# A change to a kernel

A Trainium2 kernel in raw Bass. Each change is traced through the code before it is run; then its result is given, and at the end why.

## The inputs

From the reference program:

~~~python
D_MODEL = 1024
BATCH = 1
SEQ = 512
DEPTH = 2
ATT_HEADS = 8
ATT_KV_HEADS = 2
HEAD_DIM = 64
IDX_HEADS = 8
IDX_DIM = 64
TOPK_MAX = 256
Q_BLOCK = 128
ROPE_THETA = 10000.0
RWKV_HEADS = 4
RWKV_HEAD = 64
RWKV_DECAY_LORA = 32
RWKV_A_LORA = 32
RWKV_MV_LORA = 32
RWKV_GATE_LORA = 64
RWKV_GN_EPS = 64e-5
GDN_HEADS = 4
GDN_HEAD = 64
GDN_CONV = 4
GDN_CHUNK = 64
D_FF = 2816
NORM_EPS = 1e-6
ATT_W = ATT_HEADS * HEAD_DIM
KV_W = ATT_KV_HEADS * HEAD_DIM
RWKV_W = RWKV_HEADS * RWKV_HEAD
GDN_W = GDN_HEADS * GDN_HEAD
MIX_W = ATT_W + RWKV_W + GDN_W
ATT_SPLITS = (ATT_W, KV_W, KV_W, IDX_HEADS * IDX_DIM, IDX_DIM, IDX_HEADS)
RWKV_SPLITS = (RWKV_W, RWKV_W, RWKV_W, RWKV_DECAY_LORA, RWKV_A_LORA, RWKV_GATE_LORA)
GDN_SPLITS = (GDN_W, GDN_W, GDN_W, GDN_W, GDN_HEADS, GDN_HEADS)
RWKV_IN = sum(RWKV_SPLITS)
GROUP_SPLITS = (sum(ATT_SPLITS), RWKV_IN, sum(GDN_SPLITS))
IN_W = sum(GROUP_SPLITS)
GRID_W = 64
CTX_LEN = 256
N_EVEN = (DEPTH + 1) // 2
N_ODD = DEPTH // 2
def setup_inputs(seed=0):
    out = dict(first_inputs(seed))
    for name, value in second_inputs(seed + 1).items():
        if name != "x":
            out[name + "_2"] = value
    return out
def setup_inputs(seed=0):
    import zlib
    import numpy as np
    out = dict(_drawn_inputs(seed))
    spreads = {}
    factors = {'att_q_norm': 8.0,
     'att_k_norm': 8.0,
     'rwkv_a0': 3.08,
     'rwkv_gn_w': 5.625,
     'rwkv_gn_b': 5.206,
     'rwkv_v0': 8.0,
     'rwkv_v_down': 7.233,
     'rwkv_v_up': 7.099,
     'gdn_o_norm': 4.679,
     'ctx_2': 6.401,
     'ada_b_2': 2.751,
     'norm1_g_2': 2.783,
     'norm2_g_2': 4.311,
     'q_norm_g_2': 8.0,
     'kv_norm_g_2': 8.0,
     'q_gain_2': 8.0,
     'k_gain_2': 8.0}
    for name, (base, spread) in spreads.items():
        noise = np.random.default_rng([zlib.crc32(name.encode()), seed]).standard_normal(out[name].shape)
        drawn = base * np.exp(spread * noise) if base else spread * noise
        out[name] = __import__('jax').numpy.asarray(drawn.astype(out[name].dtype))
    for name, factor in factors.items():
        out[name] = (out[name] * factor).astype(out[name].dtype)
    return out
~~~

## The kernel

This version passes the check below. Parts that the changes do not touch are left out, as marked.

~~~python
from contextlib import ExitStack
import numpy as np
import concourse.bass as bass
from concourse import mybir
P = 128
T = 512
D = 1024
KD = D // P
FF = 2816
NF = FF // P
DEPTH = 2
TB = T // P
CTX = 256
TK = T + CTX
HD = 64
QKD = 96
NORM_EPS = 1e-6
RING = 4
FFN_ORDER = (7, 4, 5, 6, 0, 1, 2, 3)
TILE = 1024
# ... lines 21 to 26 left out
ATT_TILES = 12
# ... lines 28 to 34 left out
BASE = {}
N_TILES = 0
for _name, _n in PHASES:
    BASE[_name] = N_TILES
# ... lines 39 to 41 left out
ADA_PER_FFN = ADA_TILES // 4
# ... lines 43 to 57 left out
CONSTS = [("ident", P), ("ones", P), ("ones_head", P), ("rot", P), ("cos", T), ("sin", T), ("strict", P), ("incl", P),
          ("causal_neg", P), ("decay_neg", P), ("sel_pair", 2 * P), ("sel_head", 4 * P), ("eps", 4), ("levels", N_LEVELS * P)]
CONSTS_2 = [("rot2", P), ("cos2", T), ("sin2", T)]
CONST_AT = {}
# ... lines 62 to 70 left out
EPS_NORM, EPS_L2, EPS_GN, EPS_ONE = range(4)
GN_EPS = 64e-5
# ... lines 73 to 78 left out
def build_program(nc, io, out):
# ... lines 80 to 82 left out
    with ExitStack() as ctx:
        def sb(name, shape, dt=F32):
            return ctx.enter_context(nc.sbuf_tensor(name, shape, dt))
        S = {}
        def sem(*names):
            for name in names:
                S[name] = ctx.enter_context(nc.semaphore(name))
# ... lines 90 to 93 left out
        w_hi = sb("w_hi", [P, RING, TILE], F32R)
        sil = sb("sil", [P, 2, T])
        sq = sb("sq", [P, 2, T])
        squares = (sq[:, 0, :], sq[:, 1, :], sil[:, 0, :], sil[:, 1, :])
        rtok = sb("rtok", [P, TB])
# ... lines 99 to 107 left out
        with nc.sbuf_tensor("w_raw", [P, RING, TILE], F32) as w_raw:
            pass
        w_lo = sb("w_lo", [P, RING, TILE], F32R)
        with nc.sbuf_tensor("core_mem", [P, 16, T], F32) as core_mem:
            pass
        h_hi = sb("h_hi", [P, KD, T], F32R)
        h_lo = sb("h_lo", [P, KD, T], F32R)
        with ExitStack() as ffn_scope:
            a_hi = ffn_scope.enter_context(nc.sbuf_tensor("a_hi", [P, NF, T], F32R))
            a_lo = ffn_scope.enter_context(nc.sbuf_tensor("a_lo", [P, NF, T], F32R))
            ada_raw = ffn_scope.enter_context(nc.sbuf_tensor("ada_raw", [P, 2, TILE], F32))
        with ExitStack() as mla_scope:
            def rounded(name, shape):
                return mla_scope.enter_context(nc.sbuf_tensor(name, shape, F32R))
# ... lines 122 to 128 left out
        mem = sb("mem", [P, 48, T])
        ps = ctx.enter_context(nc.psum_tensor("ps", [P, 8, T], F32))
        def const(name, lo=0, n=P):
            return consts[:, CONST_AT[name] + lo:CONST_AT[name] + lo + n]
        def param(name, c=0, n=1):
            return params[:, PARAM_AT[name] + c:PARAM_AT[name] + c + n]
# ... lines 135 to 139 left out
        def eps(which):
            return const("eps", which, 1)
# ... lines 142 to 145 left out
        U_KI, U_QI, U_K, U_Q, U_V, U_MISC = 0, 2, 6, 7, 1, 11
        U_Z, U_Y = 27, 29
        def att_unit(m):
            return {1: U_MISC, 11: U_V}.get(m, m)
# ... lines 150 to 172 left out
        HALF = T // 2
# ... lines 174 to 190 left out
        INDEX_PAIRS = [(n, c) for n in (3, 2, 1) for c in range(4)]
        FIRST_INDEX_TILE = 6
        def index_pair(tile):
# ... lines 194 to 199 stand in the diff
            return core_mem[:, S_P + i, :] if i < 2 else sq[:, i - 2, :]
        N_PAIRS = len(ITEMS) // 2
# ... lines 202 to 233 left out
        x_loaded = [ctx.enter_context(nc.semaphore(f"x_loaded{s}")) for s in range(2)]
        w_loaded = [ctx.enter_context(nc.semaphore(f"w_loaded{s}")) for s in range(RING)]
# ... lines 236 to 241 stand in the diff
        sem("proj_out", "rot_ready", "roped", "head_sq", "head_sum", "head_std", "head_inv", "head_spread", "head_done")
        sem("wi_ready", "v_ready", "v_out", "index_ready", "relu_ready", "score_added", "bonus_taken")
        sem("s_ready", "max_ready", "p_ready", "p_turned", "pt_out", "pv_done", "o_taken", "ot_ready", "y_att_out")
        sem("shifted", "lora_in", "lora_ready", "gates_ready", "decay_in", "decay_ready", "kk_in", "vf_moved", "vd_ready", "vd_out",
            "vu_ready", "v_gate", "bonus_in", "bonus_sum", "rwkv_ready", "turned", "turned_out")
        sem("conv_ready", "conv_act", "sp_in", "sp_exp", "sp_ln", "g_ready", "beta_ready", "g_turned", "g_taken", "spread_ready", "spread_taken", "eg_ready", "dt_ready",
            "kd_ready", "gdn_ready")
        sem("gram_ready", "gram_taken", "small_ready", "diagonal_ready", "diagonal_spread", "t1_ready", "t1_out", "dx_ready", "merged16", "merged32", "merged64", "a_gram_ready", "a_gram_out",
            "r_ready", "r_out", "u_ready", "u_out", "y_ready", "y_out", "s_next", "s_out")
        sem("mean_ready", "centred")
        sem("ctx_loaded", "consts2_loaded", "ctx_sq", "ctx_sum", "ctx_std", "ctx_f", "ctx_hi", "ctx_ready", "ctx_out",
# ... lines 253 to 255 left out
        block = ctx.enter_context(nc.Block())
        @block.sync
        def _(sp):
            first, last = 2 * P, CONST_AT["eps"]
            half = KD // 2
            x_t = io["x_t"].rearrange("(k p) t -> p k t", p=P)
            sp.dma_start(x[:, 0:half, :], x_t[:, 0:half, :]).then_inc(x_loaded[0], 16)
            sp.dma_start(consts[:, 0:first], io["consts"][:, 0:first]).then_inc(S["basics_loaded"], 16)
# ... lines 264 to 266 left out
            sp.dma_start(x[:, half:, :], x_t[:, half:, :]).then_inc(x_loaded[1], 16)
            for s in range(RING):
                sp.dma_start(w_raw[:, s, :], io["tiles"][s]).then_inc(w_loaded[s], 16)
            sp.dma_start(consts[:, first:last], io["consts"][:, first:last]).then_inc(S["consts_loaded"], 16)
# ... lines 271 to 274 left out
            with sp.Fori(1, stream_tiles // RING) as i:
                for s in range(RING):
                    sp.wait_ge(S["w_used"], RING * i + (s + 1 - RING))
                    sp.dma_start(w_raw[:, s, :], io["tiles"][RING * i + s]).then_inc(w_loaded[s], 16)
            sp.wait_ge(S["x_ready"], KD * sum(n.startswith("ffn") or n.endswith("_out") or "mix_out" in n for n in run))
# ... lines 280 to 283 left out
        def _(pool):
            with pool.Fori(0, stream_tiles // RING) as i:
                for s in range(RING):
                    pool.wait_ge(S["w_hi_ready"], RING * i + (s + 1))
                    nc.gpsimd.tensor_tensor(w_lo[:, s, :], w_raw[:, s, :], w_hi[:, s, :].bitcast(F32),
                                            ALU.subtract).then_inc(S["w_lo_ready"], 1)
        @block.scalar
        def _(act):
            seen = {}
            def due(name, n=1):
                seen[name] = seen.get(name, 0) + n
                return seen[name]
            def link(ins):
                ins.then_inc(S["act_order"], 1)
                act.wait_ge(S["act_order"], due("act_order"))
            def round_tile(t, i=None, step=RING):
                if i is None and t >= stream_tiles:
                    return
                turn = t // RING + 1
                act.wait_ge(w_loaded[t % RING], 16 * turn if i is None else 16 * i + 16 * turn)
                nc.scalar.activation(w_hi[:, t % RING, :], w_raw[:, t % RING, :], ACT.Copy).then_inc(S["w_hi_ready"], 1)
            def square_x(n, k, updates):
                if updates:
                    act.wait_ge(S["x_ready"], KD * (updates - 1) + n + 1)
                else:
                    act.wait_ge(x_loaded[k // (KD // 2)], 16)
# ... lines 310 to 315 stand in the diff
                    if not updates and 3 <= n < 5:
                        round_tile(n - 3)
                if between:
                    between()
                act.wait_ge(S["ss_ready"], seen["sq_slot"])
                nc.scalar.activation(rtok[:, :], ps[:, 7, 0:TB], ACT.Sqrt, scale=1.0 / D, bias=eps(EPS_NORM)).then_inc(S["std_ready"], 1)
# ... lines 322 to 347 stand in the diff
                        loaded = due("cond_loaded", 16)
                    load_ada(ADA_PER_FFN * n)
# ... lines 350 to 367 stand in the diff
                down = base + 2 * NF
                for t in range(down, down + 2):
                    round_tile(t + 4)
                with act.Fori(0, 2) as i:
                    for r in range(RING):
                        round_tile(down + 6 + r, i)
                for t in range(down + 10, down + 13):
                    round_tile(t + 4)
                if n < 2 * DEPTH + 1:
                    if n < 4:
# ... lines 378 to 384 stand in the diff
            act.wait_ge(S["basics_loaded"], 48)
            seen["late_tiles"] = range(2, RING)
            def head_roots(bank, chunks, scale, which_eps):
                act.wait_ge(S["head_sum"], due("head_sum"))
                n = 2 * TB * chunks
# ... lines 390 to 396 stand in the diff
                    for x in range(2):
                        i = due("relu") - 1
                        act.wait_ge(S["index_ready"], i + 1)
                        if i >= 2:
                            act.wait_ge(S["score_added"], i - 1)
# ... lines 402 to 409 stand in the diff
                        nc.scalar.activation(mem[:, 33 + m - U_K, :], mem[:, m, :], ACT.Square).then_inc(S["head_sq"], 1)
                    if index_pair(m) is not None:
                        index_relus(index_pair(m))
                base = BASE[f"rec_in{l}"]
                for m in range(REC_TILES):
# ... lines 415 to 419 left out
                    act.wait_ge(S["w_used"], base + m + 1)
                    nc.scalar.activation(rec_out(m), ps[:, m % 2, :], ACT.Copy).then_inc(S["proj_out"], 1)
                    if m == 0:
                        act.wait_ge(S["v_ready"], l + 1)
                        nc.scalar.activation(mem[:, 45, :], ps[:, 7, :], ACT.Copy).then_inc(S["v_out"], 1)
# ... lines 425 to 532 left out
            def core_step(l, n):
# ... lines 534 to 555 left out
                if n:
                    act.wait_ge(S["u_ready"], b)
                    nc.scalar.activation(C_U, ps[:, 0, :], ACT.Copy).then_inc(S["u_out"], 1)
                if n < TB:
                    for g in range(2):
                        act.wait_ge(S["dx_ready"], merge_turn(b, 6, g) + 1)
                        inv_t = heads(inv_t_units(n)[:, g, :])
                        nc.scalar.activation(inv_t[0:HD, :, HD:P], ps[0:HD, 4 + g, HALF:T].rearrange("p (h t) -> p h t", h=4), ACT.Copy).then_inc(S["merged64"], 1)
                if n + 1 < TB:
                    spread_diagonal(l, n + 1)
                if n:
                    act.wait_ge(S["y_ready"], b)
                    at = (n - 1) * P
                    by_pair = lambda first: ps[:, first:first + 5:4, 0:P]
                    nc.scalar.activation(rw[:, 0:2, 1 + at:1 + at + P], by_pair(2), ACT.Copy)
                    nc.scalar.activation(mem[:, 37:39, blk(n - 1)], by_pair(3), ACT.Copy).then_inc(S["y_out"], 1)
            def post(l, updates):
# ... lines 573 to 576 left out
                round_h((0, 1))
                head_roots(4, 2, 1.0 / HD, EPS_NORM)
                round_h((2, 3))
# ... lines 580 to 586 stand in the diff
                    act.wait_ge(S["x_ready"], KD * updates)
                    act.dma_start(ctx_x, io["ctx_t"].rearrange("(k p) t -> p k t", p=P)).then_inc(S["ctx_loaded"], 16)
                norm_x(order, updates, load_ctx, lambda k: ada_col(0, 0, k))
                act.wait_ge(S["ctx_loaded"], 16)
                nc.scalar.activation(ctx_sq, ctx_x, ACT.Square).then_inc(S["ctx_sq"], 1)
                for m in range(6):
                    if m == 2:
                        act.wait_ge(S["ctx_sum"], 1)
                        nc.scalar.activation(mem2[:, CTX_STD, 0:CTX], ps[:, 6, 0:CTX], ACT.Sqrt, scale=1.0 / D, bias=eps(EPS_NORM)).then_inc(S["ctx_std"], 1)
                        act.wait_ge(S["ctx_f"], 1)
                        nc.scalar.activation(hc_hi[:, :, :], ctx_x, ACT.Copy).then_inc(S["ctx_hi"], 1)
                    act.wait_ge(S["w_used"], base + m + 1)
                    bank = ps[:, m % 2, :]
                    out = cq[:, m, :] if m < 3 else ckv[:, m - 3, 0:T] if m < 5 else kpe[:, 0:T]
                    nc.scalar.activation(out, bank, ACT.Copy).then_inc(S["proj_out"], 1)
                    if m >= 3:
                        out = ckv[:, m - 3, T:TK] if m < 5 else kpe[:, T:TK]
                        nc.scalar.activation(out, ps[:, 2 + m % 2, 0:CTX], ACT.Copy).then_inc(S["ctx_out"], 1)
                    round_tile(base + m + 4)
                act.wait_ge(S["proj_out"], due("proj_out", 6))
# ... lines 607 to 609 left out
                def conv_tile(m):
                    act.wait_ge(S["w_used"], base + m + 1)
                    j, part = (m - 6) // 3, (m - 6) % 3
                    if part == 0:
                        if j >= 2:
                            act.wait_ge(S["u_taken"], j - 1)
                        nc.scalar.activation(mem2[:, j % 2, :], ps[:, 0, :], ACT.Copy).then_inc(S["c_out"], 1)
# ... lines 617 to 620 left out
                nc.scalar.activation(head_tok[:, TB:TB + KB], ps[:, 4, TB:TB + KB], ACT.Sqrt, scale=1.0 / 256, bias=eps(EPS_NORM)).then_inc(S["lat_std"], 1)
# ... lines 622 to 670 left out
                scale = float(QKD ** -0.5)
# ... lines 672 to 702 left out
            updates, order = 0, range(KD)
            for name in run:
                l = int(name[-1]) if name[-1].isdigit() else None
                if name.startswith("ffn"):
                    ffn(l, order, updates, (lambda k: ada_col(l - 4, 3, k)) if l >= 4 else None)
                    updates, order = updates + 1, FFN_ORDER
# ... lines 709 to 712 left out
                if name.startswith("mix_out"):
                    recurrences(l, updates)
                    updates, order = updates + 1, range(KD)
                if name == "mla_out":
                    mla(order, updates)
                    updates, order = updates + 1, range(KD)
                if name == "fourier_out":
                    fourier(order, updates)
                    updates, order = updates + 1, range(KD)
        @block.vector
        def _(dve):
            seen = {}
            def due(name, n=1):
                seen[name] = seen.get(name, 0) + n
                return seen[name]
            def link(ins):
                ins.then_inc(S["dve_order"], 1)
                dve.wait_ge(S["dve_order"], due("dve_order"))
            def split_h(chunks, make, shift=None):
                todo, before = None, seen.get("h_hi_ready", 0)
                for n, k in enumerate(list(chunks) + [None]):
# ... lines 734 to 756 stand in the diff
                raw = ada_raw[:, r, :]
                at = 2 * i + (ADA_PER_FFN * n + r)
                column = slice(at, at + 1) if isinstance(i, int) else bass.ds(at, 1)
                if conditions == 2:
                    spare = mem[:, 2 * NF - 4:2 * NF - 2, :].rearrange("p s t -> p (s t)")
# ... lines 762 to 776 stand in the diff
                        if n < 4:
                            ada_tile(n, j, i, conditions)
# ... lines 779 to 785 stand in the diff
                        ada_tile(n, j, NF // 2, 1)
                    lo = ADA_PER_FFN * n
                    dve.wait_ge(S["ada_used"], lo + ADA_PER_FFN + 1)
                    for c, tiles in ((0, ADA_PER_FFN), (1, 2 * both)):
                        if tiles:
                            ins = nc.vector.tensor_tensor(ada[:, c, lo:lo + tiles], ada[:, c, lo:lo + tiles], param("ada_b", lo, tiles), ALU.add)
                    link(ins)
                for half in (1, 0):
                    for d, k in enumerate(FFN_ORDER[4 - 4 * half:8 - 4 * half]):
                        if d < 3:
                            dve.wait_ge(S["down_added"], 3 * (NF * n + (NF // 2) * (2 - half) - 1) + d + 1)
# ... lines 797 to 802 stand in the diff
            dve.wait_ge(S["basics_loaded"], 48)
            for loaded in x_loaded:
                dve.wait_ge(loaded, 16)
            def rope(unit, cos, sin, rows=slice(0, P), temp=38):
# ... lines 807 to 810 left out
                link(nc.vector.tensor_tensor(mem[rows, unit, :], mem[rows, unit, :], cos, ALU.mult))
                nc.vector.tensor_tensor(mem[rows, unit, :], mem[rows, unit, :], t, ALU.add).then_inc(S["roped"], 1)
            def head_inverse(chunks, count):
                dve.wait_ge(S["head_std"], due("head_std"))
                n = 2 * TB * count
                link(nc.vector.reciprocal(head_tok[:, 0:n], head_tok[:, 0:n]))
# ... lines 817 to 829 stand in the diff
                dve.wait_ge(S["wi_ready"], l + 1)
                link(nc.vector.tensor_scalar(stat[:, ST_WI:ST_WI + 32], ps[:, 7, 0:32], float(8 ** -0.5 * HD ** -0.5), None, ALU.mult))
                V = nc.vector
# ... lines 833 to 839 left out
                for p, (n, c) in enumerate(INDEX_PAIRS):
# ... lines 841 to 859 left out
                for s in range(7):
                    if s < 5:
                        gain = param(f"att_k{l}" if s == 0 else f"att_q{l}")
                        dve.wait_ge(S["head_spread"], due("head_spread"))
                        nc.vector.scalar_tensor_tensor(mem[:, U_K + s, :], mem[:, U_K + s, :], gain, ps[:, 4 + s % 2, :], ALU.mult, ALU.mult).then_inc(S["head_done"], 1)
# ... lines 865 to 1088 left out
            def core_step(l, n):
# ... lines 1090 to 1092 left out
                half = slice(0, HALF), slice(HALF, T)
# ... lines 1094 to 1098 left out
                def a_grams():
                    pair = lambda ap: ap.rearrange("p (h t) -> p h t", h=2)
                    both = lambda mask: const(mask).unsqueeze(1).to_broadcast([P, 2, P])
# ... lines 1102 to 1111 left out
                def next_state():
                    pairs = lambda ap: ap.rearrange("p (c d) -> p c d", c=2)
# ... lines 1114 to 1140 left out
            def post(l):
# ... lines 1142 to 1150 left out
                V.scalar_tensor_tensor(o, o, param(f"o_norm{l}"), ps[:, 4:6, :], ALU.mult, ALU.mult).then_inc(S["head_done"], 1)
# ... lines 1152 to 1155 left out
                for c in range(2):
                    ins = V.tensor_scalar(y[:, c, :], y[:, c, :], param(f"gn_w{l}", c), param(f"gn_b{l}", c), ALU.mult, ALU.add)
                link(ins)
                link(V.tensor_tensor(y, y, mem[:, 9:11, :], ALU.add))
                def make(k, slot):
                    if k < 6:
                        return V.tensor_tensor(slot, y[:, k - 4, :], mem[:, 43 + k - 4, :], ALU.mult)
                    return V.tensor_tensor(slot, o[:, k - 6, :], mem[:, U_Z + k - 6, :], ALU.mult)
                split_h(range(4, KD), make)
                base = BASE[f"mix_out{l}"]
# ... lines 1166 to 1171 stand in the diff
                for k in range(KD):
                    dve.wait_ge(S["w_used"], base + k + 1)
                    nc.vector.scalar_tensor_tensor(x[:, k, :], ps[:, (k - 1) % KD, :], ada_col(layer, 2, k), x[:, k, :], ALU.mult, ALU.add).then_inc(S["x_ready"], 1)
            def mla():
                V = nc.vector
                modulate(0, 0, param("mix_g", 2 * KD, KD))
                modulate(0, 0, param("mix_g", 2 * KD, KD), 1, 1)
                norm_x(lambda k: gmod[:, 0, k:k + 1], lambda k: ada_col(0, 0, k))
# ... lines 1180 to 1189 left out
                V.tensor_tensor(hc_lo[:, :, :], ctx_x, hc_hi[:, :, :].bitcast(F32), ALU.subtract).then_inc(S["ctx_ready"], 1)
                dve.wait_ge(S["ctx_ready"], 1)
                dve.wait_ge(S["proj_out"], due("proj_out", 6))
# ... lines 1193 to 1196 left out
                for w, (factor, lat, hi, lo, gain, width) in enumerate(((ps[:, 4, :], cq, cq_hi, cq_lo, "mla_qn", 3),
# ... lines 1198 to 1203 left out
                    V.tensor_tensor(lo[:, :, :], lat, hi[:, :, :].bitcast(F32), ALU.subtract).then_inc(S["lat_ready"], 1)
# ... lines 1205 to 1241 left out
                scale = float(QKD ** -0.5)
# ... lines 1243 to 1300 left out
        def _(pe):
            seen = {}
            def due(name, n=1):
                seen[name] = seen.get(name, 0) + n
                return seen[name]
# ... lines 1306 to 1310 left out
            def linear_tile(bank, t, i=None, step=RING):
                pe.wait_ge(S["w_lo_ready"], t + 1 if i is None else step * i + (t + 1))
                for k in range(KD):
                    ins = products(bank, t % RING, k * P, h_hi[:, k, :], h_lo[:, k, :], k == 0, k == KD - 1)
                ins.then_inc(S["w_used"], 1)
            def first_tiles(t, banks=(0, 1), order=range(KD)):
                pe.wait_ge(S["w_lo_ready"], t + 2)
                for n, k in enumerate(order):
                    pe.wait_ge(S["h_hi_ready"], due("h_ready"))
                    for r in range(2):
                        block, slot = slice(k * P, (k + 1) * P), (t + r) % RING
                        nc.tensor.matmul(ps[:, banks[r], :], w_hi[:, slot, block], h_hi[:, k, :], start=(n == 0), stop=False, skip_group_check=True)
                        nc.tensor.matmul(ps[:, banks[r], :], w_lo[:, slot, block], h_hi[:, k, :], start=False, stop=False, skip_group_check=True)
                    pe.wait_ge(S["h_ready"], seen["h_ready"])
                    for r in range(2):
                        block, slot = slice(k * P, (k + 1) * P), (t + r) % RING
                        ins = nc.tensor.matmul(ps[:, banks[r], :], w_hi[:, slot, block], h_lo[:, k, :], start=False, stop=(n == KD - 1), skip_group_check=True)
                        if n == KD - 1:
                            ins.then_inc(S["w_used"], 1)
            def sum_chunk(n):
                pe.wait_ge(S["sq_ready"], due("sq_ready"))
                for j in range(TB):
                    ins = nc.tensor.matmul(ps[:, 7, j:j + 1], squares[n % len(squares)][:, j * P:(j + 1) * P], const("ones", 0, 1),
                                           start=(n == 0 and j == 0), stop=(n == KD - 1), skip_group_check=True)
                ins.then_inc(S["ss_ready"], 1)
                seen["early"] = n + 1
            def sum_squares():
# ... lines 1338 to 1357 stand in the diff
                down = base + 2 * NF
                def down_tile(half, pair, i=None):
                    t = down + (1 - half) * (NF // 2) + pair
                    turn = 0 if i is None else RING * i
                    pe.wait_ge(S["w_lo_ready"], turn + (t + 1))
                    if half:
                        pe.wait_ge(S["a_ready"], 2 * turn + (NF * n + 2 * pair + 4))
                    for d, c in enumerate(FFN_ORDER[4 - 4 * half:8 - 4 * half]):
# ... lines 1366 to 1369 left out
                        ins.then_inc(S["down_added"] if d < 3 else S["w_used"], 1)
                for half in (1, 0):
                    if half == 0:
                        pe.wait_ge(S["af_ready"], NF * n + NF + 2)
# ... lines 1374 to 1392 left out
            def head_norms(chunks, sums, banks):
                pe.wait_ge(S["head_sq"], due("head_sq"))
                head_sums(chunks, sums).then_inc(S["head_sum"], 1)
                pe.wait_ge(S["head_inv"], due("head_inv"))
                for chunk, bank in zip(chunks, banks):
# ... lines 1398 to 1400 left out
                return [mem[:, u, :] for u in units]
            def attention(l):
# ... lines 1403 to 1409 stand in the diff
                        pe.wait_ge(S["roped"], r - 1)
                    nc.tensor.matmul(ps[:, 2 + r % 2, :], const("rot"), mem[:, unit, :], start=True, stop=True).then_inc(S["rot_ready"], 1)
# ... lines 1412 to 1414 left out
                roped0 = seen.get("roped", 0)
                def index_scores(p):
# ... lines 1417 to 1421 left out
                        pe.wait_ge(S["relu_ready"], done)
                    for x in range(2):
# ... lines 1424 to 1436 stand in the diff
                    if 4 <= m < 8:
                        rot(U_QI + m - 4)
# ... lines 1439 to 1442 left out
                due("proj_out", ATT_TILES)
                base = BASE[f"rec_in{l}"]
                first = seen["proj_out"]
                head0 = seen.get("head_done", 0)
                for m in range(REC_TILES):
                    pe.wait_ge(S["proj_out"], first + m - 1)
                    linear_tile(ps[:, m % 2, :], base + m)
                    if m == 0:
                        pe.wait_ge(S["proj_out"], first)
# ... lines 1452 to 1625 left out
            def core_step(l, n):
# ... lines 1627 to 1635 left out
                both = lambda u: mem[:, u, blk(last)]
                slot = lambda ru, hh, j: ru[:, P * j + HD * hh:P * j + HD * hh + HD]
# ... lines 1638 to 1760 left out
            def mla():
                base = BASE["mla_in"]
                first = seen["proj_out"]
# ... lines 1764 to 1871 left out
                items = [(n, h) for n in range(TB) for h in range(8)]
# ... lines 1873 to 1958 left out
def _ffn_tiles(gate, up, down):
    g, u = _tiles(gate), _tiles(up)
    both = np.stack([g, u], 1).reshape(2 * NF, P, TILE)
# ... lines 1962 to 2038 left out
def _consts():
# ... lines 2040 to 2042 left out
    half = HD // 2
# ... lines 2044 to 2055 left out
    c["eps"] = np.tile(np.array([[NORM_EPS, L2_EPS, GN_EPS, 1.0]]), (P, 1))
    first = np.concatenate([np.asarray(c[n], f32) for n, _ in CONSTS], 1)
# ... lines 2058 to 2092 left out
~~~

## The check

Each version is built for the chip and then run in the instruction-level simulator with its race detector on. The run must end, and the outputs must be finite and agree with the reference within bounds. A version can fail by a data race, a semaphore race, a deadlock, NaN or inf, wrong values, a read of memory that it has not written, or a refusal by the build. The simulator fills memory that was never written with NaN and refuses most reads of bytes that still belong to an earlier tile.

## Change 1, to the kernel above

~~~diff
--- before.py
+++ after.py
@@ -194,6 +194,19 @@
             p = tile - FIRST_INDEX_TILE
             return p if 0 <= p < len(INDEX_PAIRS) else None
         FROM_LAST = (KD - 1, *range(KD - 1))
+        RAW_NEXT = {"ffn0": "att_in0", "mix_out0": "ffn1", "ffn1": "ffn2", "ffn2": "att_in1", "mix_out1": "ffn3"}
+        RAW = {after: name for name, after in RAW_NEXT.items()}
+        def raw_parts(name):
+            if RAW[name].startswith("ffn"):
+                return h_hi, h_lo
+            return a_lo[:, 6:6 + KD, :], a_lo[:, 6 + KD:6 + 2 * KD, :]
+        def raw_order(name):
+            return FFN_ORDER if RAW[name].startswith("ffn") else tuple(range(KD))
+        def raw_gain(name, k):
+            n = int(name[-1])
+            return param("ffn_g" if name.startswith("ffn") else "mix_g", KD * n + k)
+        def raw_rstd(name):
+            return mem[:, 27 if name.startswith("ffn") else 47, :]
         ATT_ORDER = (0, 3, 2, 1)
         ITEMS = [(n, c, hh) for n in ATT_ORDER for c in range(4) for hh in range(2)]
         def probs_unit(i):
@@ -236,6 +249,7 @@
         ada_loaded = [ctx.enter_context(nc.semaphore(f"ada_loaded{s}")) for s in range(2)]
         sem("basics_loaded", "consts_loaded", "w_hi_ready", "w_lo_ready", "w_used", "out_stored")
         sem("sq_ready", "ss_ready", "std_ready", "rtok_ready", "rstd_ready", "hf_ready", "h_hi_ready", "h_ready", "x_ready")
+        sem("raw_hi", "raw_lo", "raw_used", "raw_scaled", "raw_evened")
         sem("silu_ready", "af_ready", "a_hi_ready", "a_ready", "down_added")
         sem("cond_loaded", "cond_ready", "ada_used")
         sem("dve_order", "act_order")
@@ -310,6 +324,30 @@
                 if due("sq_slot") > len(squares):
                     act.wait_ge(S["ss_ready"], seen["sq_slot"] - len(squares))
                 nc.scalar.activation(squares[n % len(squares)], x[:, k, :], ACT.Square).then_inc(S["sq_ready"], 1)
+            def raise_raw(name, k):
+                nc.scalar.activation(raw_parts(name)[0][:, k, :], x[:, k, :], ACT.Copy, scale=raw_gain(name, k)).then_inc(S["raw_hi"], 1)
+            def norm_raw(name, updates):
+                order, base = raw_order(name), BASE[name]
+                for n in range(seen.pop("early"), KD):
+                    square_x(n, order[n], updates)
+                todo = order[seen.pop("raw_early"):]
+                for k in todo[:len(todo) // 2]:
+                    raise_raw(name, k)
+                act.wait_ge(S["ss_ready"], seen["sq_slot"])
+                nc.scalar.activation(rtok[:, :], ps[:, 7, 0:TB], ACT.Sqrt, scale=1.0 / D, bias=eps(EPS_NORM)).then_inc(S["std_ready"], 1)
+                for k in todo[len(todo) // 2:]:
+                    raise_raw(name, k)
+                for t in seen.pop("late_tiles"):
+                    round_tile(t)
+                for n, k in enumerate(order):
+                    act.wait_ge(S["hf_ready"], due("hf_ready"))
+                    if n < KD - 1:
+                        act.wait_ge(S["raw_used"], due("raw_used"))
+                    else:
+                        act.wait_ge(S["w_used"], base + 2)
+                    nc.scalar.activation(h_hi[:, k, :], sil[:, n % 2, :], ACT.Copy).then_inc(S["h_hi_ready"], 1)
+                    if n in (4, 6):
+                        round_tile(base + 4 + (n - 4) // 2)
             def norm_x(order, updates, between=None, shift=None):
                 for n in range(seen.pop("early", 0), KD):
                     square_x(n, order[n], updates)
@@ -322,26 +360,33 @@
                 for t in seen.pop("late_tiles"):
                     round_tile(t)
                 round_h(range(KD), shift)
-            def round_out(base, updates):
+            def round_out(base, updates, after=None):
                 for k in range(KD - 1):
                     round_tile(base + k + 4)
                     if k:
                         square_x(k - 1, k - 1, updates + 1)
+                        if after:
+                            raise_raw(after, k - 1)
+                seen["raw_early"] = KD - 2
                 seen["early"] = KD - 2
                 seen["late_tiles"] = [base + KD - 1 + 4]
             def round_h(chunks, shift=None):
-                for k in chunks:
+                for n, k in enumerate(chunks):
                     act.wait_ge(S["hf_ready"], due("hf_ready"))
                     if shift is None:
-                        ins = nc.scalar.activation(h_hi[:, k, :], sil[:, k % 2, :], ACT.Copy)
+                        ins = nc.scalar.activation(h_hi[:, k, :], sil[:, n % 2, :], ACT.Copy)
                     else:
-                        ins = nc.scalar.activation(h_hi[:, k, :], sil[:, k % 2, :], ACT.Identity, bias=shift(k))
+                        ins = nc.scalar.activation(h_hi[:, k, :], sil[:, n % 2, :], ACT.Identity, bias=shift(k))
                     ins.then_inc(S["h_hi_ready"], 1)
             def load_ada(q):
                 act.dma_start(ada_raw[:, q % 2, :], io["ada_tiles"][q]).then_inc(ada_loaded[q % 2], 16)
             def ffn(n, order, updates, shift=None):
-                base = BASE[f"ffn{n}"]
-                norm_x(order, updates, shift=shift)
+                name = f"ffn{n}"
+                base, raw, after = BASE[name], name in RAW, RAW_NEXT.get(name)
+                if raw:
+                    norm_raw(name, updates)
+                else:
+                    norm_x(order, updates, shift=shift)
                 if n < 4:
                     for c, row in enumerate(cond_rows(n)):
                         act.dma_start(row, io["cond"][c].partition_broadcast(P)).then_inc(S["cond_loaded"], 16)
@@ -350,18 +395,27 @@
                     act.wait_ge(S["cond_loaded"], loaded)
                     for row in cond_rows(n):
                         nc.scalar.activation(row, row, ACT.Silu).then_inc(S["cond_ready"], 1)
-                with act.Fori(0, NF // 2) as i:
+                def pairs(i):
                     for j in range(2):
-                        act.wait_ge(S["w_used"], base + 4 * i + (2 * j + 2))
+                        from_raw = raw and isinstance(i, int) and j == 0
                         act.wait_ge(S["a_ready"], NF * n + 2 * i + (j + 1))
-                        nc.scalar.activation(sil[:, j, :], ps[:, 2 * j, :], ACT.Silu).then_inc(S["silu_ready"], 1)
-                        round_tile(base + 4 + 2 * j, i)
-                        round_tile(base + 5 + 2 * j, i)
+                        if from_raw:
+                            act.wait_ge(S["raw_scaled"], due("raw_scaled"))
+                            nc.scalar.activation(sil[:, 0, :], sil[:, 0, :], ACT.Silu).then_inc(S["silu_ready"], 1)
+                        else:
+                            act.wait_ge(S["w_used"], base + 4 * i + (2 * j + 2))
+                            nc.scalar.activation(sil[:, j, :], ps[:, 2 * j, :], ACT.Silu).then_inc(S["silu_ready"], 1)
+                            round_tile(base + 4 + 2 * j, i)
+                            round_tile(base + 5 + 2 * j, i)
                         if n < 4:
                             act.wait_ge(S["ada_used"], ADA_PER_FFN * n + 2 * i + (j + 1))
                             act.dma_start(ada_raw[:, 1 - j, :], io["ada_tiles"][2 * i + (ADA_PER_FFN * n + j + 1)]).then_inc(ada_loaded[1 - j], 16)
                         act.wait_ge(S["af_ready"], NF * n + 2 * i + (j + 3))
                         nc.scalar.activation(a_hi[:, 2 * i + j, :], sil[:, j, :], ACT.Copy).then_inc(S["a_hi_ready"], 1)
+                if raw:
+                    pairs(0)
+                with act.Fori(int(raw), NF // 2) as i:
+                    pairs(i)
                 if n < 4:
                     act.wait_ge(S["ada_used"], ADA_PER_FFN * n + NF + 1)
                     load_ada(ADA_PER_FFN * n + NF + 1)
@@ -378,7 +432,10 @@
                         act.wait_ge(S["ada_used"], ADA_PER_FFN * (n + 1) + 1)
                     for c in range(KD // 2):
                         square_x(c, FFN_ORDER[c], updates + 1)
-                    seen["early"] = KD // 2
+                    if after:
+                        for c in range(KD // 2):
+                            raise_raw(after, FFN_ORDER[c])
+                    seen["early"] = seen["raw_early"] = KD // 2
                 for t in range(down + 13, down + NF - 1):
                     round_tile(t + 4)
                 seen["late_tiles"] = [down + NF - 1 + 4]
@@ -390,7 +447,7 @@
                 nc.scalar.activation(head_tok[:, 0:n], ps[:, bank, 0:n], ACT.Sqrt, scale=scale, bias=eps(which_eps)).then_inc(S["head_std"], 1)
             def attention(l, order, updates):
                 base = BASE[f"att_in{l}"]
-                norm_x(order, updates)
+                norm_raw(f"att_in{l}", updates)
                 def index_relus(p):
                     n = INDEX_PAIRS[p][0]
                     w = (n + 1) * P
@@ -402,8 +459,9 @@
                         nc.scalar.activation(mem[:, 43 + x, 0:w], ps[:, 5 + x, 0:w], ACT.Relu).then_inc(S["relu_ready"], 1)
                 for m in range(ATT_TILES):
                     act.wait_ge(S["w_used"], base + m + 1)
-                    nc.scalar.activation(mem[:, att_unit(m), :], ps[:, m % 2, :], ACT.Copy).then_inc(S["proj_out"], 1)
-                    round_tile(base + m + 4)
+                    nc.scalar.activation(mem[:, att_unit(m), :], ps[:, 4 + m if m < 2 else m % 2, :], ACT.Copy).then_inc(S["proj_out"], 1)
+                    if m >= 2:
+                        round_tile(base + m + 4)
                     done = due("proj_out")
                     if U_K <= m < U_K + 5:
                         act.wait_ge(S["proj_out"], done)
@@ -580,7 +638,7 @@
                 act.wait_ge(S["head_spread"], due("head_spread"))
                 head_roots(2, 2, 1.0 / HD, EPS_GN)
                 round_h(range(4, KD))
-                round_out(BASE[f"mix_out{l}"], updates)
+                round_out(BASE[f"mix_out{l}"], updates, RAW_NEXT[f"mix_out{l}"])
             def mla(order, updates):
                 base = BASE["mla_in"]
                 def load_ctx():
@@ -734,23 +792,35 @@
                     if k is not None:
                         if n >= 2:
                             dve.wait_ge(S["h_ready"], before + n - 1)
-                        make(k, sil[:, k % 2, :]).then_inc(S["hf_ready"], 1)
+                        make(k, sil[:, n % 2, :]).then_inc(S["hf_ready"], 1)
                     if todo is not None:
                         dve.wait_ge(S["h_hi_ready"], due("h_hi_ready"))
-                        slot, hi = sil[:, todo % 2, :], h_hi[:, todo, :].bitcast(F32)
+                        slot, hi = sil[:, (n - 1) % 2, :], h_hi[:, todo, :].bitcast(F32)
                         if shift is None:
                             ins = nc.vector.tensor_tensor(h_lo[:, todo, :], slot, hi, ALU.subtract)
                         else:
                             ins = nc.vector.scalar_tensor_tensor(h_lo[:, todo, :], slot, shift(todo), hi, ALU.add, ALU.subtract)
                         ins.then_inc(S["h_ready"], 1)
                     todo = k
-            def norm_x(gain, shift=None):
+            def lower_raw(name, k):
+                hi, lo = raw_parts(name)
+                dve.wait_ge(S["raw_hi"], due("raw_hi"))
+                nc.vector.scalar_tensor_tensor(lo[:, k, :], x[:, k, :], raw_gain(name, k), hi[:, k, :].bitcast(F32), ALU.mult, ALU.subtract).then_inc(S["raw_lo"], 1)
+            def norm_x(gain, shift=None, raw=None):
+                todo = raw_order(raw)[seen.pop("raw_early"):] if raw else ()
+                for k in todo[:len(todo) // 2]:
+                    lower_raw(raw, k)
                 dve.wait_ge(S["std_ready"], due("std_ready"))
                 nc.vector.reciprocal(rtok[:, :], rtok[:, :]).then_inc(S["rtok_ready"], 1)
+                for k in todo[len(todo) // 2:]:
+                    lower_raw(raw, k)
                 dve.wait_ge(S["rstd_ready"], due("rstd_ready"))
+                rstd = raw_rstd(raw) if raw else ps[:, 7, :]
+                if raw:
+                    link(nc.vector.tensor_copy(rstd, ps[:, 7, :]))
                 def make(k, slot):
-                    return nc.vector.scalar_tensor_tensor(slot, x[:, k, :], gain(k), ps[:, 7, :], ALU.mult, ALU.mult)
-                split_h(range(KD), make, shift)
+                    return nc.vector.scalar_tensor_tensor(slot, x[:, k, :], gain(k), rstd, ALU.mult, ALU.mult)
+                split_h(raw_order(raw) if raw else range(KD), make, shift)
             def ada_tile(n, r, i, conditions):
                 dve.wait_ge(S["cond_ready"], seen["cond_ready"])
                 dve.wait_ge(ada_loaded[r], 16 * i + 16 * (ADA_PER_FFN // 2 * n + 1))
@@ -762,15 +832,24 @@
                     nc.vector.scalar_tensor_tensor(spare, raw, 1.0, cond_rows(n)[1], ALU.mult, ALU.mult, accum_out=ada[:, 1, column])
                 nc.vector.scalar_tensor_tensor(raw, raw, 1.0, cond_rows(n)[0], ALU.mult, ALU.mult, accum_out=ada[:, 0, column]).then_inc(S["ada_used"], 1)
             def ffn(n, gain, shift, gate):
-                base = BASE[f"ffn{n}"]
-                norm_x(gain, shift)
+                name = f"ffn{n}"
+                base, raw, after = BASE[name], name in RAW, RAW_NEXT.get(name)
+                norm_x(gain, shift, name if raw else None)
                 both = ADA_CTX // 2 if n == 0 else 0
                 if n < 4:
                     seen["cond_ready"] = seen.get("cond_ready", 0) + len(cond_rows(n))
                 def activations(i, conditions):
                     for j in range(2):
-                        dve.wait_ge(S["silu_ready"], NF * n + 2 * i + (j + 1))
-                        nc.vector.tensor_tensor(sil[:, j, :], sil[:, j, :], ps[:, 2 * j + 1, :], ALU.mult).then_inc(S["af_ready"], 1)
+                        if raw and isinstance(i, int) and j == 0:
+                            dve.wait_ge(S["h_ready"], seen["h_hi_ready"])
+                            dve.wait_ge(S["w_used"], base + 2)
+                            nc.vector.tensor_tensor(sil[:, 0, :], ps[:, 0, :], raw_rstd(name), ALU.mult).then_inc(S["raw_scaled"], 1)
+                            dve.wait_ge(S["silu_ready"], NF * n + 1)
+                            link(nc.vector.tensor_tensor(sil[:, 0, :], sil[:, 0, :], ps[:, 1, :], ALU.mult))
+                            nc.vector.tensor_tensor(sil[:, 0, :], sil[:, 0, :], raw_rstd(name), ALU.mult).then_inc(S["af_ready"], 1)
+                        else:
+                            dve.wait_ge(S["silu_ready"], NF * n + 2 * i + (j + 1))
+                            nc.vector.tensor_tensor(sil[:, j, :], sil[:, j, :], ps[:, 2 * j + 1, :], ALU.mult).then_inc(S["af_ready"], 1)
                         dve.wait_ge(S["a_hi_ready"], NF * n + 2 * i + (j + 1))
                         nc.vector.tensor_tensor(a_lo[:, 2 * i + j, :], sil[:, j, :], a_hi[:, 2 * i + j, :].bitcast(F32),
                                                 ALU.subtract).then_inc(S["a_ready"], 1)
@@ -779,7 +858,9 @@
                 if both:
                     with dve.Fori(0, both) as i:
                         activations(i, 2)
-                with dve.Fori(both, NF // 2) as i:
+                if raw:
+                    activations(0, 1)
+                with dve.Fori(max(both, int(raw)), NF // 2) as i:
                     activations(i, 1)
                 if n < 4:
                     for j in range(ADA_PER_FFN - NF):
@@ -797,6 +878,10 @@
                         else:
                             dve.wait_ge(S["w_used"], base + 2 * NF + (NF // 2) * (2 - half))
                         nc.vector.scalar_tensor_tensor(x[:, k, :], ps[:, k, :], gate(k), x[:, k, :], ALU.mult, ALU.add).then_inc(S["x_ready"], 1)
+                    if half and after:
+                        for k in FFN_ORDER[0:KD // 2]:
+                            lower_raw(after, k)
+                seen["raw_early"] = KD // 2
             nc.vector.memset(stat[:, 0:100], 0.0).then_inc(S["af_ready"], 2)
             nc.vector.memset(stat[:, 100:150], 0.0).then_inc(S["a_ready"], 2)
             nc.vector.memset(stat[:, 150:200], 0.0).then_inc(S["ada_used"], 1)
@@ -817,13 +902,18 @@
                 wide = chunks.rearrange("p u (c d) -> p (u c) d", d=HD)
                 nc.vector.tensor_copy(wide, head_tok[:, 0:n].unsqueeze(2).to_broadcast([P, n, HD])).then_inc(S["head_inv"], 1)
             def attention(l):
-                norm_x(lambda k: param("mix_g", KD * l + k))
+                norm_x(lambda k: param("mix_g", KD * l + k), raw=f"att_in{l}")
                 nc.vector.memset(rw[:, :, 0:1], 0.0)
                 nc.vector.memset(cv[:, :, 0:3], 0.0)
                 nc.vector.memset(state[:, :, :], 0.0).then_inc(S["s_out"], 1)
                 cos, sin = const("cos", 0, T), const("sin", 0, T)
                 first = seen.get("proj_out", 0)
-                dve.wait_ge(S["proj_out"], first + 1)
+                dve.wait_ge(S["proj_out"], first + 2)
+                rstd = raw_rstd(f"att_in{l}")
+                for unit in (U_KI, U_MISC):
+                    ins = nc.vector.tensor_tensor(mem[:, unit, :], mem[:, unit, :], rstd, ALU.mult)
+                ins.then_inc(S["raw_evened"], 1)
+                dve.wait_ge(S["raw_evened"], l + 1)
                 rope(U_KI, cos, sin)
                 for j in range(4):
                     rope(U_QI + j, cos, sin)
@@ -1166,6 +1256,9 @@
                 for k in range(KD):
                     dve.wait_ge(S["w_used"], base + k + 1)
                     V.tensor_tensor(x[:, k, :], x[:, k, :], ps[:, (k - 1) % KD, :], ALU.add).then_inc(S["x_ready"], 1)
+                    if 0 < k < KD - 1:
+                        lower_raw(RAW_NEXT[f"mix_out{l}"], k - 1)
+                seen["raw_early"] = KD - 2
             def modulate(layer, part, gain, which=0, slot=0):
                 link(nc.vector.scalar_tensor_tensor(gmod[:, slot, :], ada_cols(layer, part + 1, which), 1.0, gain, ALU.add, ALU.mult))
             def add_gated(base, layer):
@@ -1338,20 +1431,52 @@
                 for n in range(seen.get("early", 0), KD):
                     sum_chunk(n)
                 seen["early"] = 0
+                spread_rstd()
+            def spread_rstd():
                 pe.wait_ge(S["rtok_ready"], due("rtok_ready"))
                 for j in range(TB):
                     ins = nc.tensor.matmul(ps[:, 7, j * P:(j + 1) * P], rtok[:, j:j + 1].to_broadcast([P, P]), const("ident"), start=True, stop=True)
                 ins.then_inc(S["rstd_ready"], 1)
+            def raw_tiles(name, banks):
+                (hi, lo), t = raw_parts(name), BASE[name]
+                for n in range(seen.get("early", 0), KD - 1):
+                    sum_chunk(n)
+                pe.wait_ge(S["w_lo_ready"], t + 2)
+                for n, k in enumerate(raw_order(name)):
+                    block = slice(k * P, (k + 1) * P)
+                    pe.wait_ge(S["raw_hi"], due("raw_chunk"))
+                    for r in range(2):
+                        nc.tensor.matmul(ps[:, banks[r], :], w_hi[:, (t + r) % RING, block], hi[:, k, :], start=(n == 0), stop=False, skip_group_check=True)
+                        nc.tensor.matmul(ps[:, banks[r], :], w_lo[:, (t + r) % RING, block], hi[:, k, :], start=False, stop=False, skip_group_check=True)
+                    pe.wait_ge(S["raw_lo"], seen["raw_chunk"])
+                    for r in range(2):
+                        ins = nc.tensor.matmul(ps[:, banks[r], :], w_hi[:, (t + r) % RING, block], lo[:, k, :], start=False, stop=(n == KD - 1), skip_group_check=True)
+                        if n == KD - 1:
+                            ins.then_inc(S["w_used"], 1)
+                    if n < KD - 1:
+                        ins.then_inc(S["raw_used"], 1)
+                    if n == 0:
+                        sum_chunk(KD - 1)
+                        seen["early"] = 0
+                    if n == 2:
+                        spread_rstd()
             def ffn(n):
-                base = BASE[f"ffn{n}"]
-                sum_squares()
+                name = f"ffn{n}"
+                base, raw = BASE[name], name in RAW
+                if not raw:
+                    sum_squares()
                 def up_pair(i, j):
                     pe.wait_ge(S["af_ready"], NF * n + 2 * i + (j + 1))
                     linear_tile(ps[:, 2 * j, :], base + 2 * j, i)
                     linear_tile(ps[:, 2 * j + 1, :], base + 2 * j + 1, i)
                 pe.wait_ge(S["af_ready"], NF * n + 1)
-                first_tiles(base)
-                up_pair(0, 1)
+                if raw:
+                    raw_tiles(name, (0, 1))
+                    pe.wait_ge(S["af_ready"], NF * n + 2)
+                    first_tiles(base + 2, (2, 3), raw_order(name))
+                else:
+                    first_tiles(base)
+                    up_pair(0, 1)
                 with pe.Fori(1, NF // 2) as i:
                     for j in range(2):
                         up_pair(i, j)
@@ -1403,7 +1528,6 @@
                 base = BASE[f"att_in{l}"]
                 first = seen.get("proj_out", 0)
                 rot0 = seen.get("rot", 0)
-                sum_squares()
                 def rot(unit):
                     r = due("rot") - 1
                     if r - rot0 >= 2:
@@ -1424,13 +1548,14 @@
                         rows = slice(HD * x, HD * x + HD)
                         nc.tensor.matmul(ps[:, 5 + x, 0:(n + 1) * P], mem[rows, U_QI + c, blk(n)], mem[rows, U_KI, 0:(n + 1) * P],
                                          start=True, stop=True).then_inc(S["index_ready"], 1)
-                first_tiles(base)
-                for m in range(2, ATT_TILES):
+                raw_tiles(f"att_in{l}", (4, 5))
+                first_tiles(base + 2, (0, 1), raw_order(f"att_in{l}"))
+                for m in range(4, ATT_TILES):
                     pe.wait_ge(S["proj_out"], first + m - 1)
                     linear_tile(ps[:, m % 2, :], base + m)
-                    if m == 2:
+                    if m == 4:
+                        pe.wait_ge(S["raw_evened"], l + 1)
                         rot(U_KI)
-                    if m == 3:
                         for n in range(TB):
                             ins = nc.tensor.transpose(ps[:, 7, 8 * n:8 * n + 8], mem[ROW_WI:ROW_WI + 8, U_MISC, blk(n)], const("ident")[0:8, 0:8])
                         ins.then_inc(S["wi_ready"], 1)
~~~

### Trace

1. Diff inventory.
   - Helpers: `RAW_NEXT`, `raw_parts` (h_hi/h_lo, or a_lo[6:14] and a_lo[14:22]), `raw_rstd` (mem 27 or 47). Five semaphores are added.
   - Scalar: `raise_raw` and `norm_raw`. `round_out` raises early chunks. `round_h` and `split_h` pick the sil slot by n. `ffn` peels pair 0. Attention reads banks 4, 5 for m<2.
   - Vector: `lower_raw`, `norm_x` with rstd copied to SBUF, peeled `activations(0, 1)`, `raw_evened`, lowers in ffn and mix_out.
   - Tensor: `spread_rstd` split off, `raw_tiles`, ffn and attention first tiles; `rot(U_KI)` moves to m=4.

2. Aliases. a_hi 22, a_lo 22 and ada_raw (4 units of 512) add to 48 units, the size of mem, allocated after that scope closes. On that reading a_lo is mem 22..43 and ada_raw is mem 44..47. Raw hi in a_lo is mem 28..35 and lo is mem 36..43; mem 27 is a_lo[5], outside both. mem 47 is the end of ada_raw slot 1.

3. Does raising during mix_out overwrite live mem? `post` still reads mem 27, 28 (U_Z) and 43, 44 in `make`. `raise_raw(after, k - 1)` follows `square_x`, which waits x_ready, and the Vector engine raises that only after the `hf_ready` of every `make`. Lo units are written by Vector after `raw_hi`. Those printed readers are finished by then.

4. mix_out pace. ACT k=1: round_tile(base+5), square 0, raise 0; the last trip k=6 raises chunk 5, so `raw_early` = 6. Vector lowers k-1 for k=1..6, also 0..5. The lower of chunk 0 needs raw_hi, which needs x_ready of chunk 0, already raised by k=0. There is no circle: ACT waits only for w_used of a tile that Tensor issues independently.

5. ffn pace. `raise_raw` runs on 7, 4, 5, 6 after four squares; Vector lowers the same four after its half-1 adds. x[:, k] read by `lower_raw` was written by the same engine, and the Trainium skill warns that a same-engine read-after-write needs a semaphore. The chain x_ready → square wait → raw_hi → Vector wait supplies one. h_hi and h_lo are free there, the up matmuls having finished before their activations fed the down half.

6. `raw_tiles` start. Could Tensor overwrite banks 0, 1 while mix_out adds still read them? Banks are (k-1)%8: bank 0 is k=1, bank 1 is k=2. `sum_chunk` up to chunk 6 runs first; its sq_ready needs x_ready of chunk 6, so the reads at k=1, 2 are done. After an ffn, chunk 6 in order is x chunk 2, so banks 0, 1, 2 are read. Bank 3 is wanted only by `first_tiles(base + 2, (2, 3))`, after `sum_chunk(KD - 1)`. Attention's banks 4, 5 were freed in half 1.

7. Deadlock over the statistics? Tensor needs raw chunk 0 hi and lo before `sum_chunk(7)`; both exist early (6 or 4 chunks). ACT raises half the rest, then waits ss_ready 8, which follows n=0. Vector lowers the same half, waits std_ready, then raises rtok_ready. Tensor needs rtok at n=2, and chunks 1, 2 exist. ACT and Vector finish the other half without needing rstd, so Tensor reaches n=7.

8. Overwriting raw by normalised h. ACT waits `raw_used` 1..7 for n=0..6, and `w_used` base+2 for n=7. Tensor raises raw_used for n<7 on the last lo product, so both hi and lo reads of chunk n are over. Vector's h_lo write follows h_hi_ready. Counts are seven per raw phase on both sides, and raw_hi, raw_lo are eight on every engine.

9. Weight ring. The late tile is base+3. n=4 and n=6 round base+4 and base+5, needing w_used base+1 and base+2 from raw_tiles. ffn's peeled j=0 skips those two rounds; j=1 rounds base+6, base+7; Fori i=1 starts with base+8. Attention rounds from m=2: base+6. `first_tiles(base + 2)` needs w_lo_ready base+4, tile base+3. No tile is skipped or repeated.

10. Peeled activation. Vector waits h_ready and w_used base+2, writes sil 0 = gate × rstd, raises raw_scaled. ACT applies Silu in place and raises silu_ready NF·n+1. Vector multiplies by bank 1, links, multiplies by rstd, raises af_ready. The value is silu(g·r)·(u·r), as required, since r depends only on the token column. One PSUM input per instruction is legal. Tensor's i=1, j=0 waits af_ready NF·n+3, after both banks were read. a_lo[5] is written at i=2, after the last rstd use; a_lo[6] at i=3, after raw reads.

11. sil slot parity. The printed partial calls (0,1), (2,3), 4..7 start even, so n%2 equals k%2 there; FFN_ORDER uses n on both engines. Squares in sil 0, 1 are consumed before rstd_ready, before the first `make`.

12. Attention. ACT copies banks 4, 5 for m=0, 1, then 0, 1 for m=2, 3. Tensor m=4 waits proj_out first+3, so bank 0 is read; m=5 waits first+4. Vector waits first+2, scales U_KI and U_MISC by mem 47 and raises raw_evened. Tensor waits it before `rot(U_KI)` and the wi transposes into bank 7, whose rstd was copied out and linked earlier. Index scores use banks 5, 6 from tile 6, when proj_out first+5 has shown banks 4, 5 read.

13. Does mem 47 meet an ada DMA? The tail tiles of the preceding ffn were consumed by Vector through ada_loaded, and that engine waits ada_used before its ada add. The next printed load_ada is in the following ffn. The middle of attention's use of mem 44..47 is partly left out; printed relus begin at m=6, past raw_evened.

14. Gains: `ffn_g` at KD·n+k and `mix_g` at KD·l+k. The latter matches the lambda; the ffn call site is left out. `scale=` as a [P,1] operand is legal by the Trainium skill's account of ACTIVATE. The new hi outputs land in F32R tensors, as the old ones did.

15. Forecast: no printed line gives a failure. The riskiest access is ACT overwriting h_hi[k] while raw products may still read it, closed by `act.wait_ge(S["raw_used"], due("raw_used"))` and `base + 2` for the last chunk. What remains uncertain is reuse of mem in the left-out lines. A pass is expected.

Verdict before the run: it passes the check (chance of passing: 83 in 100).

### Result

The version passed the check. It also gave the right result on a Trainium2 chip.

## Why change 1 passed

A near version failed with a data race:

~~~text
PsumBankConflict: PSUM bank conflict (core 0): Activation READ(ps) and the earlier DVE READ(ps) both use PSUM bank 7, partitions 0-31, and nothing orders them: the earlier instruction is DVE instruction #125 and engine Activation is only synchronized with DVE instructions through #121.
[cut]
~~~

From that version to this one (the hunks that bear on the fault; 4 others are left out):

~~~diff
--- before.py
+++ after.py
@@ -340,6 +340,4 @@
                 for t in seen.pop("late_tiles"):
                     round_tile(t)
-                act.wait_ge(S["rstd_ready"], due("rstd_ready"))
-                nc.scalar.activation(raw_rstd(name), ps[:, 7, :], ACT.Copy).then_inc(S["rstd_out"], 1)
                 for n, k in enumerate(order):
                     act.wait_ge(S["hf_ready"], due("hf_ready"))
@@ -819,6 +816,9 @@
                     lower_raw(raw, k)
                 dve.wait_ge(S["rstd_ready"], due("rstd_ready"))
+                rstd = raw_rstd(raw) if raw else ps[:, 7, :]
+                if raw:
+                    link(nc.vector.tensor_copy(rstd, ps[:, 7, :]))
                 def make(k, slot):
-                    return nc.vector.scalar_tensor_tensor(slot, x[:, k, :], gain(k), ps[:, 7, :], ALU.mult, ALU.mult)
+                    return nc.vector.scalar_tensor_tensor(slot, x[:, k, :], gain(k), rstd, ALU.mult, ALU.mult)
                 split_h(raw_order(raw) if raw else range(KD), make, shift)
             def ada_tile(n, r, i, conditions):
~~~

The change computes the first two tiles from un-normalised chunks, so rstd is needed again to scale their outputs and is kept in SBUF, in `raw_rstd`. The delicate place is who reads bank 7.

Here Vector alone reads it after `rstd_ready`: `link(nc.vector.tensor_copy(rstd, ps[:, 7, :]))`. Every `make` of a raw norm then takes the SBUF copy, and `link` makes Vector wait for the copy before using it.

In the near version ACT copied bank 7 with `nc.scalar.activation(raw_rstd(name), ps[:, 7, :], ACT.Copy)`, while Vector's `make` read `ps[:, 7, :]` too. Both waited only for `rstd_ready`, so neither was ordered after the other. The message names that pairing: an Activation READ and an earlier DVE READ in bank 7, nothing ordering them. That its DVE instruction #125 is a `make` is likely; the message prints no source line.

The PSUM page of the Trainium skill decides it: two engines in one bank and quadrant collide, reads against reads included. Moving the copy to Vector leaves one reader engine, in queue order. ACT's earlier read of bank 7 for the square root is ordered by `std_ready`, Tensor's rewrite by `rtok_ready`. Attention's transposes into bank 7 wait for `raw_evened`, which Vector raises after the copy.

The trace in hindsight. The forecast was right. The deciding fact got only half a line in step 12, "whose rstd was copied out and linked earlier"; the trace never asked which engines read bank 7 together, and put the main risk at h_hi reuse.

Step 6 is right that after an ffn chunk 6 in order is x chunk 2 (`FFN_ORDER[6]` is 2) and that banks 0, 1, 2 are then read. Its "Bank 3 is wanted only by" is too narrow: attention, which also follows an ffn, takes bank 3 through `rot`, whose output is `ps[:, 2 + r % 2, :]`; that comes after `raw_tiles`, so the conclusion stands.

Step 4 is false in "ACT waits only for w_used": in `round_out`, `round_tile` waits for `w_loaded`, and `square_x` waits for `x_ready` and, once its four slots are used, for `ss_ready`.

Steps 2 and 13 rested on left-out lines for mem aliasing, and step 14 on the ffn call site. The pass settles those doubts for the simulator; the chip run gave the right result.

To carry over. When a change adds a copy out of a PSUM bank, list every engine that reads that bank between the same two semaphores: two engines that only read one bank and quadrant still need an order between them.
